# A change to a kernel

A Trainium2 kernel in raw Bass. Each change is traced through the code before it is run; then its result is given, and at the end why.

## The inputs

From the reference program:

~~~python
D_MODEL = 1024
BATCH = 1
SEQ = 1024
DEPTH = 2
DEC_BATCH = 8
DEC_SEQ = 8
PAST_LEN = 1024
PAGE_SIZE = 128
HEAD_DIM = 64
N_EVEN = (DEPTH + 1) // 2
N_ODD = DEPTH // 2
NSA_HEADS = 8
NSA_KV = 2
NSA_REP = NSA_HEADS // NSA_KV
CMP_STRIDE = 16
CMP_BLOCK = 2 * CMP_STRIDE
CMP_HIDDEN = 2 * HEAD_DIM
SEL_BLOCK = 64
N_SELECT = 16
WINDOW = 512
Q_BLOCK = 128
ROPE_DIM = HEAD_DIM // 4
ROPE_THETA = 500000.0
RWKV_HEADS = 8
RWKV_WIDTH = RWKV_HEADS * HEAD_DIM
LORA_W = 64
LORA_A = 64
LORA_G = 128
RWKV_GN_EPS = 64e-5
GLA_HEADS = 4
GLA_DK = D_MODEL // 2 // GLA_HEADS
GLA_DV = D_MODEL // GLA_HEADS
GLA_RANK = 16
GLA_TAU = 16.0
GLA_CHUNK = 64
D_FF = ((8 * D_MODEL // 3 + 255) // 256) * 256
NSA_Q = NSA_HEADS * HEAD_DIM
NSA_KVW = 3 * 2 * NSA_KV * HEAD_DIM
NSA_IN = NSA_Q + NSA_KVW + 3 * NSA_HEADS
RWKV_IN = 3 * RWKV_WIDTH + LORA_W + LORA_A + LORA_G
EVEN_IN = NSA_IN + RWKV_IN
MIX_WIDTH = NSA_Q + RWKV_WIDTH
GLA_KW = GLA_HEADS * GLA_DK
GLA_VW = GLA_HEADS * GLA_DV
~~~

The reference program's inputs, by name, type and shape:

~~~text
x_prompt: float32 [1, 1024, 1024]
x_sample: float32 [8, 8, 1024]
cache_nsa_kv: float32 [1, 80, 128, 4, 2, 64]
cache_nsa_win: float32 [1, 8, 512, 2, 2, 64]
state_rwkv: float32 [1, 8, 8, 64, 64]
state_rwkv_shift: float32 [1, 8, 1792]
state_gla: float32 [1, 8, 4, 128, 256]
page_table: int32 [8, 8]
norm_mix: float32 [2, 1024]
norm_ffn: float32 [2, 1024]
w_in_even: float32 [1, 1024, 3096]
nsa_qnorm: float32 [1, 64]
nsa_knorm: float32 [1, 3, 64]
cmp_w1: float32 [1, 2, 32, 64, 128]
cmp_w2: float32 [1, 2, 128, 64]
cmp_pe: float32 [1, 2, 32, 64]
rwkv_mu: float32 [1, 1792]
rwkv_w0: float32 [1, 512]
rwkv_wB: float32 [1, 64, 512]
rwkv_a0: float32 [1, 512]
rwkv_aB: float32 [1, 64, 512]
rwkv_gB: float32 [1, 128, 512]
rwkv_kk: float32 [1, 512]
rwkv_ka: float32 [1, 512]
rwkv_rk: float32 [1, 8, 64]
rwkv_ln_w: float32 [1, 512]
rwkv_ln_b: float32 [1, 512]
w_out_even: float32 [1, 1024, 1024]
w_in_odd: float32 [1, 1024, 3088]
gla_gate_up: float32 [1, 16, 512]
gla_gate_b: float32 [1, 512]
gla_norm: float32 [1, 256]
w_out_odd: float32 [1, 1024, 1024]
ffn_gate: float32 [2, 1024, 2816]
ffn_up: float32 [2, 1024, 2816]
ffn_down: float32 [2, 2816, 1024]
~~~

## The kernel

This version passes the check below. Parts that the changes do not touch are left out, as marked.

~~~python
from contextlib import ExitStack
import numpy as np
import concourse.bass as bass
from concourse import mybir
F32 = mybir.dt.float32
F32R = mybir.dt.float32r
I32 = mybir.dt.int32
BF16 = mybir.dt.bfloat16
ALU = mybir.AluOpType
ACT = mybir.ActivationFunctionType
AX = mybir.AxisListType.X
ds = bass.ds
P = 128
D = 1024
KT = D // P
# ... lines 16 to 81 left out
    def next(self, engine, n=1):
# ... lines 83 to 85 left out
class Signal(Counted):
    def __init__(self, nc, ctx, name):
        Counted.__init__(self, ctx.enter_context(nc.semaphore(name)))
def signals(nc, ctx, prefix, listed):
    return names(**{n: Signal(nc, ctx, prefix + n) for n in listed.split()})
def allocate(nc, ctx):
# ... lines 92 to 100 left out
    low = ctx.enter_context(nc.sbuf_tensor("resid_low", [P, KT, TOK], F32R))
    g = names(nc=nc, param=param, col=col, resid=resid, resid_low=low, mean=sb("mean", [P, P]))
# ... lines 103 to 111 left out
def allocate_mixer(g, ctx, shapes):
# ... lines 113 to 124 left out
    if layer == 0:
        ctx.enter_context(g.nc.sbuf_tensor("act_place", [P, KT, TOK], F32))
# ... lines 127 to 154 left out
FF_SEMS = "early high both " \
# ... lines 156 to 166 left out
def output_and_feed_forward(g, layer, act_in, waiting, held, w_out, gain, w_gate, w_up, w_down, hid, const_size, resid_from, resid_to, win_to, win_from):
# ... lines 168 to 170 left out
    with ExitStack() as ctx:
        def at(n, offset, shape, dt=F32):
            with ExitStack() as own:
                if offset:
                    own.enter_context(nc.sbuf_tensor(f"{name}{n}_before", [P, offset], F32))
                return own.enter_context(nc.sbuf_tensor(name + n, shape, dt))
# ... lines 177 to 214 left out
        early, high, both = (Counted(x) for x in (fs.early, fs.high, fs.both))
# ... lines 216 to 338 left out
        def _(pool):
            def low_out(i):
                pool.wait_ge(hi, i + 1)
                k = 2 if i == 0 else 0
                if k:
                    early.mark(pool.tensor_tensor(wl[0][:, 0:k, :], loaded(0)[:, 0:k, :], wh[0][:, 0:k, :].bitcast(F32), ALU.subtract))
                pool.tensor_tensor(wl[i % 2][:, k:KT, :], loaded(i)[:, k:KT, :], wh[i % 2][:, k:KT, :].bitcast(F32), ALU.subtract).then_inc(lo, 1)
# ... lines 346 to 435 left out
        def _(act):
# ... lines 437 to 506 left out
            for k in range(begun):
                if layer == 1:
                    act.wait_ge(g.acts_here[k], 16)
                high.mark(act.activation(ah[k][:, :], act_in[:, k, :], ACT.Copy))
            high_out(0)
            for k in range(begun, KT):
# ... lines 513 to 516 left out
                high.mark(act.activation(ah[k][:, :], act_in[:, k, :], ACT.Copy))
# ... lines 518 to 613 left out
        def _(dve):
            def subtract(to, x, y):
                return dve.tensor_tensor(to, x, y, ALU.subtract)
# ... lines 617 to 629 left out
            def set_difference(j):
                subtract(block_sum(j, 4), half(j, 1), half(j, 0))
            def set_sums(j):
# ... lines 633 to 636 left out
                dve.scalar_tensor_tensor(a(3), a(4), own, a(6), ALU.mult, ALU.subtract)
                dve.drain()
                dve.scalar_tensor_tensor(a(2), half(j + 4, 0), other, a(3), ALU.mult, ALU.add).then_inc(sums_ready, 1)
            def third_sum(j):
                dve.scalar_tensor_tensor(block_sum(j, 5), half(j, 1), gain[:, j:j + 1], block_sum(j, 6), ALU.mult, ALU.subtract)\
                   .then_inc(sums_ready, 1)
            def opening(j, s):
                dve.wait_ge(set_high[s], j + 1)
                to, high = set_of(j, 1, s), set_of(j, 0, s).bitcast(F32)
                if s in (0, 1, 4):
                    t = j + 4 * (s == 1)
                    x = block_sum(j, 4) if s == 4 else half(t, 0)
                    m = dve.scalar_tensor_tensor(to, x, gain[:, t:t + 1], high, ALU.mult, ALU.subtract)
                else:
                    m = subtract(to, block_sum(j, s), high)
                m.then_inc(set_low[s], 1)
            def next_set(p, s):
                for x, (a, z) in enumerate(zone_parts(p)):
                    dve.wait_ge(set_high[s], 4 + 2 * p + x + 1)
                    m = subtract(part(sets, a, z, 1, s), part(sets_raw, a, z, 1, s), part(sets, a, z, 0, s).bitcast(F32))
                m.then_inc(set_low[s], 1)
            def quarter_sums(n):
# ... lines 659 to 664 left out
                subtract(to[2], a21, a11)
                dve.drain()
                subtract(to[0], a11, to[1])
                dve.drain()
                dve.tensor_tensor(to[3], a12, to[0], ALU.add).then_inc(summed, 1)
            def low_quarters(n, f):
# ... lines 671 to 673 left out
                subtract(ql[f][:, 0:k, :], x, qh[f][:, 0:k, :].bitcast(F32)).then_inc(quarter_low[f], 1)
            def low_sum(n, i):
                k = len(zones(n))
                dve.wait_ge(sum_high, 4 * n + i + 1)
                subtract(sl[:, i, 0:k, :], sum_of(n, i), sh[:, i, 0:k, :].bitcast(F32)).then_inc(sum_low, 1)
# ... lines 679 to 703 left out
            def turn(i):
# ... lines 705 to 709 left out
                subtract(turned[:, 2, :], quarter(ups, 1), quarter(ups, 0))
                subtract(turned[:, 3, :], quarter(ups, 1), quarter(ups, 3))
                dve.drain()
                subtract(turned[:, 1, :], turned[:, 2, :], quarter(ups, 3))
# ... lines 714 to 718 left out
            for k in range(KT):
                high.next(dve)
                if layer == 1 and k == 5:
                    dve.wait_ge(lo, 2)
                both.mark(subtract(al[k][:, :], act_in[:, k, :], ah[k][:, :].bitcast(F32)))
# ... lines 724 to 857 left out
def nsa_project(g, d, rw, c):
# ... lines 859 to 865 left out
    with ExitStack() as ctx:
# ... lines 867 to 983 left out
        def _(dve):
# ... lines 985 to 1006 left out
            for t, R in tiles:
# ... lines 1008 to 1033 left out
                dve.tensor_tensor(v[:, :, 0:8], rot[0:R, 0], rot[0:R, 1], ALU.subtract)
# ... lines 1035 to 1727 left out
def rwkv_mix(g, d, late):
    nc = g.nc
    with ExitStack() as ctx:
# ... lines 1731 to 1740 left out
        b = names(
# ... lines 1742 to 1757 left out
            low=sb("low", [P, 4, 64]), lowi=sb("lowi", [P, 4, 64]),
# ... lines 1759 to 1773 left out
def rwkv_mixed(dve, g, b, i, x, out):
# ... lines 1775 to 1777 left out
    dve.tensor_tensor(o8[:, :, 1:8], x8[:, :, 0:7], x8[:, :, 1:8], ALU.subtract)
    dve.tensor_tensor(o8[:, :, 0:1], b.shift[:, i, :].unsqueeze(2), x8[:, :, 0:1], ALU.subtract)
# ... lines 1780 to 1782 left out
def rwkv_features(g, d, b, s, w_here, small, st_here, sq, rs):
# ... lines 1784 to 1791 left out
    with nc.Block() as block:
# ... lines 1793 to 1899 left out
        def _(dve):
            ar = lambda which: b.ar[0][:, :, which, :]
            chunked = lambda x: x.rearrange("p (c t) -> p c t", t=64)
            def mixed(x):
# ... lines 1904 to 1907 left out
                dve.tensor_tensor(out[:, 1:NP], y[:, 0:NP - 1], y[:, 1:NP], ALU.subtract)
# ... lines 1909 to 1941 left out
            s.decay_read.mark(dve.tensor_tensor(b.e[:, :], b.cum[:, :], b.lw_[:, :], ALU.subtract))
            s.a_ready.next(dve)
            dve.tensor_scalar(scratch, b.a[:, :], 1.0, col("ka"), ALU.subtract, ALU.mult)
# ... lines 1945 to 1965 left out
def rwkv_heads(g, d, b, s, w_here, st_here, stored, y_stored, filled, taken):
# ... lines 1967 to 2011 left out
    with nc.Block() as block:
# ... lines 2013 to 2033 left out
        def _(pool):
            for j in range(1, 4):
# ... lines 2036 to 2040 left out
                spared.mark(pool.tensor_scalar(b.spare[j % 2], b.a[:, :], 1.0, g.col["ka"][:, j:j + 1], ALU.subtract, ALU.mult))
        @block.tensor
        def _(pe):
# ... lines 2044 to 2067 left out
            def inverse(j, i, level):
# ... lines 2069 to 2081 left out
                for q in range(0, n if level < 6 else 0, 2):
# ... lines 2083 to 2088 left out
                    if level < last:
                        for c, f, to in tiles:
                            pe.matmul(g.ps[to, c % 2, at:at + 64], b.low[f, c, :], up_[f, c, 0, :], start=True, stop=True)
                    for c, f, to in tiles:
                        mm = pe.matmul(g.ps[to, c % 2, at + 64:at + P], b.lowi[f, c, :], up_[f, c, 1, :] if level else g.id2[f, :], start=True, stop=True)
                    if level < last:
                        for c, f, to in tiles:
                            mm = pe.matmul(g.ps[to, 5 + c % 2, at // 2:at // 2 + 64], up_[f, c, 0, :], b.low[f, c, :], start=True, stop=True)
# ... lines 2097 to 2329 left out
        def _(act):
# ... lines 2331 to 2428 left out
            def lower(i, level):
# ... lines 2430 to 2434 left out
                if level < last:
                    s.lowered.mark(act.activation(by_parity(b.low, n), lower_of(n), ACT.Copy))
# ... lines 2437 to 2457 left out
        def _(dve):
            def masks(j, i):
# ... lines 2460 to 2466 left out
                dve.tensor_tensor(b.low[:, 0:n, :], g.ps[:, 6, 0:64 * n].rearrange("p (c t) -> p c t", t=64), over(below), ALU.mult)
                dve.drain()
                dve.tensor_tensor(b.lowi[:, 0:n, :], b.low[:, 0:n, :], over(g.id2), ALU.add)
# ... lines 2470 to 2472 left out
            def inverse(j, i, level):
# ... lines 2474 to 2478 left out
                if level < 6:
                    s.powers.next(dve)
                    if level < last:
                        dve.tensor_copy(by_parity(up_[:, :, :, :].rearrange("p c x t -> p c (x t)"), n), upper_of(n))
                        s.lowered.next(dve)
                        m = dve.tensor_tensor(b.lowi[:, 0:n, :], b.low[:, 0:n, :], g.id2.unsqueeze(1).to_broadcast([P, n, 64]), ALU.add)
# ... lines 2485 to 2519 left out
            def mix(j, what, step):
# ... lines 2521 to 2523 left out
                if step == 0:
                    for c in range(3):
                        consumed(dve, j, f"{what}{c}")
                    dve.tensor_tensor(out[:, 1:NP], x[:, 0:NP - 1], x[:, 1:NP], ALU.subtract)
# ... lines 2528 to 2536 left out
            def beside(j, x):
# ... lines 2538 to 2569 left out
                if j == 0:
# ... lines 2571 to 2573 left out
                    if x == 8:
                        dve.drain()
                        summed.mark(dve.tensor_tensor(b.lw_[:, :], b.cum[:, :], b.lw_[:, :], ALU.subtract))
# ... lines 2577 to 2619 left out
                if j < 2:
# ... lines 2621 to 2623 left out
                    if x == 35:
                        dve.drain()
                        summed.mark(dve.tensor_tensor(b.lw_[:, :], b.cum[:, :], b.lw_[:, :], ALU.subtract))
# ... lines 2627 to 2654 left out
GLA_SLOTS = 3
def gla_units():
    return ["G"] + [x + str(n) for n in range(4) for x in (("K", "Q", "A", "B") if n == 0 else ("K", "Q", "A", "B", "R", "S"))] + ["R", "S"]
def gla_mix(g, d, const_size):
    nc = g.nc
    with ExitStack() as ctx:
# ... lines 2661 to 2664 left out
        with ExitStack() as first:
            first.enter_context(nc.sbuf_tensor("gl_norm_before", [P, const_size - here_size + 2 * TOK + 16], F32))
# ... lines 2667 to 2672 left out
        b = names(
            stage=two("stage", [P, KT, P]), high=sb("high", [P, GLA_SLOTS, KT, P], F32R), low=sb("low", [P, GLA_SLOTS, KT, P], F32R),
# ... lines 2675 to 2682 left out
        s = names(filled=sem("filled"), taken_a=sem("taken_a"), taken_d=sem("taken_d"), cleared=sem("cleared"), high_done=sem("high_done"), low_done=sem("low_done"))
# ... lines 2684 to 2687 left out
    return b.stage
def gla_heads(g, d, b, s, signal, here, first_here, small, st_here, st_stored, st8_stored, o_stored, rs):
# ... lines 2690 to 2694 left out
    first = "G0 K0 Q0 G1 L0 K1 G2 L1 L2 K2 Q1 Q2 V0 V1 V2 V3 V4 V5 V6 V7 V8 F0 F1 F2 F3 F4 F5 F6 F7 F8"
    middle = ("S0 L0 L1 L2 S1 K0 K1 N0 N1 S2 K2 N2 N3 N4 Q0 S3 Q1 Q2 S4 V0 V1 S5 V2 V3 S6 V4 V5 S7 V6 S8 V7 S9 V8 R0 "
              "R1 F0 F1 R2 F2 F3 R3 F4 F5 R4 F6 F7 F8 R5")
# ... lines 2698 to 2720 left out
        if n >= 4:
            consumed(eng, *order[n - 4])
    def outer_bank(h, t):
        return 2 if h == 3 and t == 9 else 0
    def gate_of(h, y):
        return (b.q, b.k)[y][:, :] if h == 3 else b.gate[:, y, :]
    rows = lambda t: P if t < 8 else NS
    units = gla_units()
    unit = {}
    for h in phases:
        n = h + 1
        if h < 0:
            unit[h, "G"] = units.index("G")
        if n < 4:
            for kind, name in (("K", "K"), ("Q", "Q"), ("V", "A")):
                unit[h, kind] = units.index(f"{name}{n}")
        if 0 <= h < 4:
            unit[h, "R"] = units.index(f"R{h + 1}") if h < 3 else len(units) - 2
    def weights(u):
        name, to = units[u], b.stage[u % 2]
        n = int(name[1]) if len(name) > 1 else 4
        if name == "G":
            return to[:, :, 64:80], d.w_gla_gd
        if name[0] in "QK":
            return to[:, :, :], d.w_gla_qk[n + 4 * (name[0] == "K")]
        if name[0] in "AB":
            o = P * (name[0] == "B")
            return to[:, :, :], d.w_gla_v[n, :, :, o:o + P]
        return to[:, :, :], d.w_gla_r[2 * (n - 1) + (name[0] == "S")]
    def used(eng, u):
        name = units[u]
        n = int(name[1]) if len(name) > 1 else 4
        if name == "G":
            full(eng, -1, "G2")
        elif name[0] in "KQ":
            full(eng, n - 1, name[0] + "2")
        elif name[0] in "AB":
            full(eng, n - 1, "V8")
        else:
            full(eng, n - 1, "R2" if name[0] == "R" else "R5")
    def next_units(h, x):
        first_of = 6 * h + 5
        listed = {(-1, "G2"): [3], (-1, "K2"): [4], (-1, "Q2"): [5], (-1, "V8"): [6, 7]}
        if h >= 0 and h < 3:
            listed |= {(h, "K2"): [first_of + 3], (h, "Q2"): [first_of + 4], (h, "V8"): [first_of + 5, first_of + 6],
                       (h, "R2"): [first_of + 7], (h, "R5"): [first_of + 8] if h < 2 else []}
        return [u for u in listed.get((h, x), []) if u < len(units)]
    with nc.Block() as block:
        @block.sync
        def _(sp):
            sp.wait_ge(s.cleared, 1)
            for u in range(2):
                sp.dma_start(*weights(u)).then_inc(first_here[u], 16)
            sp.dma_start(b.up[64:80, :], d.gate_up).then_inc(small, 16)
            sp.dma_start(g.const[:, :], d.const[:, 0:g.const.shape[1]]).then_inc(g.const_here, 16)
            sp.dma_start(b.st8[:, :, :], d.sgla[0]).then_inc(st_here, 16)
            for h in phases:
                q = h - 1
                if 0 <= q < 3:
                    consumed(sp, h, "N4")
                    sp.dma_start(d.gla_out[:, 2 * q:2 * q + 2, :], b.gate[:, :, :]).then_inc(o_stored, 16)
                if h == 3:
                    full(sp, 3, "R5")
                    sp.wait_ge(s.low_done, len(units))
                    for t in range(2):
                        sp.dma_start(b.stage[t][:, :, :], d.w_out_odd[OUT_ORDER[t]]).then_inc(g.out_here[t], 16)
                    for k in range(6):
                        if k % 2 == 0:
                            sp.wait_ge(o_stored, 16 * (k // 2 + 1))
                        sp.dma_start(g.act[:, k, :], d.gla_out[:, k, :]).then_inc(g.acts_here[k], 16)
                if 0 <= h < 4:
                    state.next(sp, 16)
                    sp.dma_start(d.gl_p[h], b.st[:, h, :]).then_inc(st_stored, 16)
                    state.next(sp, 2)
                    sp.dma_start(d.gl_s[h], b.st8[:, :, :]).then_inc(st8_stored, 16)
                if 0 <= h < 3:
                    sp.wait_ge(st8_stored, 16 * (h + 1))
                    sp.dma_start(b.st8[:, :, :], d.sgla[h + 1]).then_inc(st_here, 16)
            sp.wait_ge(st_stored, 64)
            sp.wait_ge(st8_stored, 64)
# ... lines 2801 to 2819 stand in the diff
                for x in sequence(h):
                    if x == "F8":
                        pool.wait_ge(keys.sem, n + 1)
                        if n:
                            pool.wait_ge(o_ready.sem, 9 * n)
                        qe8_ready.mark(pool.tensor_tensor(b.qe8[:, :, :], b.qe[n % 2][:, NP:TOK].unsqueeze(1).to_broadcast([P, NB, NS]), g.bcol, ALU.mult))
                        consumed(pool, h, "F8")
                        if n:
                            pool.wait_ge(outer.sem, 10 * n)
# ... lines 2829 to 2835 stand in the diff
                mm.then_inc(s.filled, 1)
            xh, xl = g.act_high, g.resid_low
            split = lambda u: (b.high[:, u % GLA_SLOTS, :, :], b.low[:, u % GLA_SLOTS, :, :])
            def dense(h, x, u, c, out, opening=False):
                o, n = CH[c]
                wh, wl = split(u)
                free(pe, h, x)
                pe.wait_ge(s.low_done, u + 1)
                for k in range(KT):
                    if opening:
                        norm.normed.next(pe)
                    for i, (w, act) in enumerate(((wh, xh), (wl, xh), (wh, xl))):
                        mm = pe.matmul(out[:, 0:n], w[:, k, :], act[:, k, o:o + n], start=(k == 0 and i == 0), stop=(k == KT - 1 and i == 2))
                done(mm)
            def values(h, x, t, out):
                u = unit[h, "V"]
                i = u % GLA_SLOTS
                wh, wl = b.high[:, i:i + 2, :, :], b.low[:, i:i + 2, :, :]
                tok = slice(t * P, t * P + P) if t < 8 else slice(TOK - P, TOK)
                free(pe, h, x)
                pe.wait_ge(s.low_done, u + 2)
                for k in range(KT):
                    for j, (act, w) in enumerate(((xh, wh), (xh, wl), (xl, wh))):
                        mm = pe.matmul(out[:, 0:256].rearrange("p (a n) -> p a n", a=2), act[:, k, tok], w[:, :, k, :],
                                       start=(k == 0 and j == 0), stop=(k == KT - 1 and j == 2))
                done(mm)
            def products_out(h, t):
                v, at, qe = b.v, b.at, b.qe[h % 2]
                out = g.ps[:, 2 + (9 * h + t) % 2, 0:256]
                if 9 * h + t >= 2:
                    o_out.next(pe)
                if t < 8:
                    two = [slice(64 * c, 64 * c + 64) for c in range(2)]
                    for hr in two:
                        pe.matmul(out[hr, :], at[hr, t, :], v[hr, t, :], start=True, stop=False)
                    for c, hr in enumerate(two):
                        mm = pe.matmul(out[hr, :], qe[:, t * P + 64 * c:t * P + 64 * c + 64], b.st[:, (2 * t + c + h) % 4, :], start=False, stop=True)
                else:
                    pe.matmul(out[0:NS, :], at[0:NS, 8, :], v[0:NS, 8, :], start=True, stop=False)
                    pe.wait_ge(st_here, 16 * (h + 1))
                    qe8_ready.next(pe)
                    for r in range(NB):
                        mm = pe.matmul(out[0:NS, :], b.qe8[:, r, :], b.st8[:, r, :], start=False, stop=(r == NB - 1))
                o_ready.mark(mm)
            def step(h, t):
                if t == 0:
                    consumed(pe, h - 1, "F8")
                    consumed(pe, h - 1, "V8")
                if t < 8:
                    if t >= 1:
                        state.next(pe, 2)
                    elif h >= 1:
                        state.next(pe)
                    for c in range(2):
                        hr = slice(64 * c, 64 * c + 64)
                        mm = pe.matmul(g.ps[:, c, 0:256], b.kt[hr, t, :], b.v[hr, t, :], start=True, stop=True)
                    outer.mark(mm)
                    if t >= 1:
                        products_out(h, t - 1)
                if t == 8:
                    state.next(pe, 2)
                    products_out(h, 7)
                    products_out(h, 8)
                    kt8_ready.next(pe)
                if t == 9 and h < 3:
                    state.next(pe)
                if t == 9 and h == 3:
                    o_out.next(pe, 2)
                if t >= 8:
                    for r in range(4 * (t - 8), 4 * (t - 8) + 4):
                        mm = pe.matmul(g.ps[:, outer_bank(h, t) + r % 4 // 2, 256 * (r % 2):256 * (r % 2) + 256], b.kt8[:, r, :], b.v[0:NS, 8, :], start=True, stop=True)
                    outer.mark(mm)
            norm.next_squared.next(pe, KT)
            norm.next_summed.next(pe, KT - 2)
            for c, (o, n) in enumerate(CH):
                pe.matmul(g.ps[:, c, 0:n], g.mean[:, :], g.next_sum[:, o:o + n], start=True, stop=False)
                pe.matmul(g.ps[:, c, 0:n], g.mean[:, :], g.next_square[:, o:o + n], start=False, stop=True).then_inc(norm.mean_ready.sem, 1)
            spare_products(pe, g.ps[:, 7, 0:256], g.mean[:, :], g.next_sum[:, 0:256], 10)
            for h in phases:
                n, q = h + 1, h - 1
# ... lines 2916 to 2960 left out
        def _(act):
# ... lines 2962 to 2979 left out
            def high(u):
                act.wait_ge(*((first_here[u], 16) if u < 2 else (here[u % 2], 16 * (u // 2))))
                if u >= GLA_SLOTS:
                    used(act, u - GLA_SLOTS)
                    act.wait_ge(s.low_done, u - GLA_SLOTS + 1)
                act.activation(b.high[:, u % GLA_SLOTS, :, :], b.stage[u % 2][:, :, :], ACT.Copy).then_inc(s.high_done, 1)
# ... lines 2986 to 2991 left out
            high(0)
            rounded(0, early)
            high(1)
            rounded(0, late)
            high(2)
# ... lines 2997 to 2999 left out
            for h in phases:
                n, q = h + 1, h - 1
                for x in sequence(h):
# ... lines 3003 to 3052 left out
                    for u in next_units(h, x):
                        high(u)
        @block.vector
        def _(dve):
            def took(m):
                m.then_inc(s.taken_d, 1)
            def step(h, t):
                dec = b.dec[h % 2]
                if t == 8:
                    o_ready.next(dve, 2)
                    dve.tensor_tensor(b.st8[:, :, :], b.st8[:, :, :], dec[:, 16:24].unsqueeze(2).to_broadcast([P, NB, 256]), ALU.mult)
                    if h == 3:
                        scale(3)
                    dve.drain()
                outer.next(dve)
                if t < 8:
                    for c in range(2):
                        n = 2 * t + c
                        if c == 1 and t >= 1:
                            o_ready.next(dve)
                        if c == 0 and t == 1 and h >= 1:
                            dve.wait_ge(st_stored, 16 * h)
                        dve.drain()
                        state.mark(dve.scalar_tensor_tensor(b.st[:, (n + 1 + h) % 4, :], b.st[:, (n + h) % 4, :], dec[:, n:n + 1],
                                                            g.ps[:, c, 0:256], ALU.mult, ALU.add))
                if t >= 8:
                    y = b.st8[:, 4 * (t - 8):4 * (t - 8) + 4, :].rearrange("p (a q) t -> p a (q t)", q=2)
                    c = outer_bank(h, t)
                    state.mark(dve.tensor_tensor(y, y, g.ps[:, c:c + 2, :], ALU.add))
            def scale(q):
                raw = b.raw[q % 2]
                rooted.next(dve)
                dve.reciprocal(b.root[:, 0:8], b.root[:, 0:8])
                dve.reciprocal(b.root[0:NS, 8:9], b.root[0:NS, 8:9])
                dve.drain()
                for y in range(2):
                    part = raw[:, 4 * y:4 * y + 4, :]
                    scaled.mark(dve.tensor_tensor(part, part, b.root[:, 4 * y:4 * y + 4].unsqueeze(2).to_broadcast([P, 4, 256]), ALU.mult))
                scaled.mark(dve.tensor_scalar(raw[0:NS, 8, :], raw[0:NS, 8, :], b.root[0:NS, 8:9], None, ALU.mult))
            def gated(h, t):
                q = h - 1
                ps = bank(h, f"N{t}")
                if t == 0:
                    consumed(dve, q, "R5")
                full(dve, h, f"N{t}")
                to = b.gate if q < 3 else g.act[:, 6:8, :]
                if t < 4:
                    y, tok = t // 2, slice(512 * (t % 2), 512 * (t % 2) + 512)
                    m = dve.scalar_tensor_tensor(to[:, y, tok], ps, g.col["gn"][:, y:y + 1], gate_of(q, y)[:, tok], ALU.mult, ALU.mult)
                else:
                    for y in range(2):
                        m = dve.scalar_tensor_tensor(to[:, y, NP:TOK], ps[:, NS * y:NS * y + NS], g.col["gn"][:, y:y + 1], gate_of(q, y)[:, NP:TOK],
                                                     ALU.mult, ALU.mult)
                took(m)
            def logs(n):
                dve.drain()
                dve.tensor_scalar(b.kd[:, :], b.cum[:, :], 0.0, None, ALU.min)
                soft.next(dve)
                dve.drain()
                dve.tensor_tensor(b.kd[:, :], b.kd[:, :], b.e[:, :], ALU.subtract)
                dve.drain()
                dve.tensor_scalar(b.kd[:, :], b.kd[:, :], 1.0 / 16.0, None, ALU.mult)
                dve.drain()
                dve.tensor_tensor_scan(b.cum[:, :], g.scan, b.kd[:, :], 0.0, ALU.mult, ALU.add)
                dve.drain()
                cp, cs = b.cum[:, 0:NP].rearrange("p (c t) -> p c t", t=64), b.cum[:, NP:TOK].rearrange("p (c t) -> p c t", t=8)
                for i, (a, z) in enumerate(((31, 3), (63, 7))):
                    dve.tensor_copy(b.ref[:, i, 0:16].unsqueeze(2), cp[:, :, a:a + 1])
                    dve.tensor_copy(b.ref[:, i, 16:24].unsqueeze(2), cs[:, :, z:z + 1])
            def shifts():
                dve.drain()
                for i, sign, to in ((0, 1, b.qs), (0, -1, b.ks), (1, -1, b.kd)):
                    for lo, hi, size in ((0, NP, 64), (NP, TOK, 8)):
                        x = b.cum[:, lo:hi].rearrange("p (c t) -> p c t", t=size)
                        y = to[:, lo:hi].rearrange("p (c t) -> p c t", t=size)
                        r = b.ref[:, i, 0:16] if lo == 0 else b.ref[:, i, 16:24]
                        r = r.unsqueeze(2).to_broadcast([P, (hi - lo) // size, size])
                        m = dve.tensor_tensor(y, x, r, ALU.subtract) if sign > 0 else dve.tensor_tensor(y, r, x, ALU.subtract)
                shifted.mark(m)
            def weighted(h, n):
                exped.next(dve)
                consumed(dve, h, "Q2")
# ... lines 3135 to 3140 stand in the diff
                dve.drain()
# ... lines 3142 to 3147 stand in the diff
                    if k >= 1:
# ... lines 3149 to 3154 stand in the diff
                n, q = h + 1, h - 1
                for x in sequence(h):
                    kind, t = x[0], int(x[1])
                    if kind == "S":
                        step(h, t)
                    if x == "S0" and q >= 0:
                        scale(q)
                    if kind == "N":
                        gated(h, t)
                    if kind == "L":
                        o, m = CH[t]
                        full(dve, h, x)
# ... lines 3167 to 3172 stand in the diff
                    if x == "V1":
                        weighted(h, n)
                    if x == "S9" and 0 <= h < 3:
                        dve.memset(b.st[:, (h + 1) % 4, :], 0.0)
                    if kind == "F":
                        R = rows(t)
                        full(dve, h, x)
                        if t == 0 and n >= 1:
                            dve.wait_ge(o_ready.sem, 9 * n)
                        dve.tensor_tensor(b.at[0:R, t, :], bank(h, x)[0:R, 0:64], (g.upto if t < 8 else g.upto8)[0:R, :], ALU.mult)
                        took(dve.tensor_copy(b.kt[0:R, t, :], bank(h, x)[0:R, P:2 * P]))
def program(nc, d, shapes):
    const_size = sum(int(np.prod(v[1:])) for v in shapes.values())
    with ExitStack() as ctx:
        g = allocate(nc, ctx)
        g.spilled = nc.dram_tensor("spilled_tokens", (P, KT, TOK), F32, kind="Internal").ap()
        g.parked = nc.dram_tensor("parked_tokens", (P, KT, TOK), F32, kind="Internal").ap()
        hid = nc.dram_tensor("hidden_sets", (PAIRS, 7, P, HALF), F32, kind="Internal").ap()
        load_inputs(g, d)
        for layer in range(2):
            g.layer = layer
            with ExitStack() as mixer:
                m = allocate_mixer(g, mixer, shapes if layer == 0 else {n: shapes[n] for n in GLA_CONST})
                m.norms = 2 * layer
                held = None
                if layer == 0:
                    with ExitStack() as nsa:
                        with ExitStack() as late:
                            rw = rwkv_mix(m, d, late)
                            nsa_layer_buffers(m, nsa)
                            c = compress_buffers(m, nsa)
                            nsa_project(m, d, rw, c)
                        nsa_compress(m, d, c)
                        sample_buffers(m, nsa)
                        nsa_prompt(m, d)
                        nsa_sample(m, d)
                else:
                    m.ff_ids = g.ff_ids
                    held = gla_mix(m, d, const_size)
            if layer == 0:
                used = set(nc.free_semaphores)
                g.ff_sems = feed_forward_signals(nc, ctx)
                g.ff_ids = sorted(used - set(nc.free_semaphores))
            g.norms = 2 * layer + 1
            output_and_feed_forward(g, layer, m.act, d.rwkv_out, held, (d.w_out_even, d.w_out_odd)[layer],
                                    g.col["ffn"][:, KT * layer:KT * layer + KT], d.wg[layer], d.wu[layer], d.wd[layer], hid, const_size, (d.x, g.spilled)[layer], (g.spilled, d.y)[layer], d.win_rows, d.cache_win_rows)
        finish_stores(g)
def finish_stores(g):
    with g.nc.Block() as block:
        @block.sync
        def _(sp):
            sp.wait_ge(g.window_copied, NB * 16)
            sp.wait_ge(g.resid_stored, 2 * KT * 16)
def pack(inp):
    inp = {k: np.asarray(v) for k, v in inp.items()}
    out = {}
    def weight(w, n):
        a, b = w.shape
        return np.ascontiguousarray(w.reshape(a // P, P, b // n, n).transpose(2, 1, 0, 3))
    def column(v):
        return v.reshape(-1, P).T
    x = np.concatenate([inp["x_prompt"].reshape(NP, D), inp["x_sample"].reshape(NS, D)])
    out["x"] = np.ascontiguousarray(x.T.reshape(KT, P, TOK).transpose(1, 0, 2))
    out["const"] = np.concatenate([v.reshape(P, -1) for v in _constants().values()], axis=1)
    w = inp["w_in_even"][0]
    q = w[:, 0:512].reshape(D, 2, 4, HD).transpose(0, 2, 1, 3).reshape(D, 512)
    kv = w[:, 512:1280].reshape(D, 3, 2, P)
    nsa = np.concatenate([q, kv[:, :, 0].reshape(D, 384), kv[:, :, 1].reshape(D, 384), w[:, 1280:1304]], axis=1)
    out["w_nsa"] = np.ascontiguousarray(nsa.reshape(KT, P, NSAW).transpose(1, 0, 2))
    order = np.concatenate([np.arange(1536, 1792)] + [np.arange(P) + 512 * s + P * j for j in range(4) for s in range(3)])
    out["w_rwkv"] = weight(w[:, 1304:][:, order], P)
    out["qk_gain"] = np.concatenate([np.tile(inp["nsa_qnorm"][0], 8), np.tile(inp["nsa_knorm"][0][:, None, :], (1, 2, 1)).reshape(-1)])
    out["cmp_w1"] = np.ascontiguousarray(inp["cmp_w1"][0].reshape(2, 16, P, P).transpose(2, 0, 1, 3))
    out["cmp_w2"] = np.ascontiguousarray(inp["cmp_w2"][0].transpose(1, 0, 2))
    out["cmp_pe"] = np.ascontiguousarray(inp["cmp_pe"][0].reshape(2, 16, P).transpose(2, 0, 1))
    cache = inp["cache_nsa_kv"][0]
    out["cache_cmp"] = np.ascontiguousarray(cache[:, :, 0:2].reshape(80, 64, 2, 2, 2, HD).transpose(0, 2, 5, 3, 4, 1).reshape(80, P, 4, 64))
    out["cache_slc"] = np.ascontiguousarray(np.concatenate([cache[:, :, 2].reshape(80, P, P).transpose(0, 2, 1), cache[:, :, 3].reshape(80, P, P)], axis=2))
    win = inp["cache_nsa_win"][0].reshape(NB, 4, P, 2, P)
    out["cache_win"] = np.ascontiguousarray(np.concatenate([win[:, :, :, 0].transpose(0, 3, 1, 2), win[:, :, :, 1].transpose(0, 2, 1, 3)], axis=3))
# ... lines 3253 to 3302 left out
~~~

## The check

Each version is built for the chip and then run in the instruction-level simulator with its race detector on. The run must end, and the outputs must be finite and agree with the reference within bounds. A version can fail by a data race, a semaphore race, a deadlock, NaN or inf, wrong values, a read of memory that it has not written, or a refusal by the build. The simulator fills memory that was never written with NaN and refuses most reads of bytes that still belong to an earlier tile. The race detector takes semaphore waits and drains, with what follows from them, as order. Queue order serves between TensorE's matmuls and transposes, except in the row-tile case below; on another engine it does not order a compute instruction's write after an earlier compute instruction's read, whatever the distance. It also counts as data races, when nothing orders them, two engines on one PSUM bank and 32-partition quadrant, reads included; two matmuls from different row tiles of one tiling mode into one bank and quadrant; and two Pool instructions in which different Q7 cores both read or both write the same 16 partitions, the cores being counted from each operand's start partition. A wait on an engine's compute instruction covers its earlier compute instructions. Most reads of SBUF or PSUM bytes last written under another tensor's name are refused, padding included.

## Change 1, to the kernel above

~~~diff
--- before.py
+++ after.py
@@ -2801,19 +2801,14 @@
             sp.wait_ge(o_stored, 48)
         @block.gpsimd
         def _(pool):
-            def low(u):
-                pool.wait_ge(s.high_done, u + 1)
-                if u >= GLA_SLOTS:
-                    used(pool, u - GLA_SLOTS)
-                pool.tensor_tensor(b.low[:, u % GLA_SLOTS, :, :], b.stage[u % 2][:, :, :], b.high[:, u % GLA_SLOTS, :, :].bitcast(F32), ALU.subtract)\
-                    .then_inc(s.low_done, 1)
+            def load_behind(u):
                 if u + 2 < len(units):
                     pool.wait_ge(s.low_done, u + 1)
                     pool.dma_start(*weights(u + 2)).then_inc(here[u % 2], 16)
             clear_signals(pool, g.ff_ids)
             pool.memset(b.stage[0][:, :, :], 0.0).then_inc(s.cleared, 1)
             for u in range(GLA_SLOTS):
-                low(u)
+                load_behind(u)
             pool.wait_ge(g.const_here, 32)
             for h in phases:
                 n = h + 1
@@ -2829,7 +2824,7 @@
                         kt8_ready.mark(pool.tensor_tensor(b.kt8, b.kt[0:NS, 8, :].unsqueeze(1).to_broadcast([NS, NB, P]),
                                                           g.brow[0:NS, :].unsqueeze(2).to_broadcast([NS, NB, P]), ALU.mult))
                     for u in next_units(h, x):
-                        low(u)
+                        load_behind(u)
         @block.tensor
         def _(pe):
             def done(mm):
@@ -3135,6 +3130,16 @@
                 for src, to in ((b.q, b.qs), (b.k, b.ks), (b.k, b.kd), (b.q, b.qe[n % 2][:, :])):
                     m = dve.tensor_tensor(to, to, src[:, :], ALU.mult)
                 keys.mark(m)
+            def low(u):
+                dve.wait_ge(s.high_done, u + 1)
+                if u >= GLA_SLOTS:
+                    used(dve, u - GLA_SLOTS)
+                dve.tensor_tensor(b.low[:, u % GLA_SLOTS, :, :], b.stage[u % 2][:, :, :], b.high[:, u % GLA_SLOTS, :, :].bitcast(F32), ALU.subtract)\
+                   .then_inc(s.low_done, 1)
+            def lows(h, x):
+                if x in ("F0", "F1"):
+                    return next_units(h, "V8")[int(x[1]):int(x[1]) + 1]
+                return next_units(h, x) if x != "V8" else []
             for c, (o, n) in enumerate(CH):
                 dve.wait_ge(norm.root_ready.sem, 3 * g.norms + c + 1)
                 dve.reciprocal(rs[:, c, 0:n], rs[:, c, 0:n])
@@ -3142,6 +3147,10 @@
                 if c == 0:
                     dve.wait_ge(g.resid_stored, 16 * KT)
                 for k in range(KT + 1):
+                    if c == 0 and k == 2:
+                        low(0)
+                    if c == 0 and k == KT - 1:
+                        low(1)
                     if k < KT:
                         signal.drafted.mark(dve.scalar_tensor_tensor(b.draft[:, k, 0:n], g.resid[:, k, o:o + n], gain[:, k:k + 1], rs[:, c, 0:n],
                                                                      ALU.mult, ALU.mult))
@@ -3149,6 +3158,8 @@
                         signal.rounded.next(dve)
                         norm.normed.mark(dve.tensor_tensor(g.resid_low[:, k - 1, o:o + n], b.draft[:, k - 1, 0:n],
                                                            g.act_high[:, k - 1, o:o + n].bitcast(F32), ALU.subtract))
+                if c == 0:
+                    low(2)
             dve.wait_ge(g.const_here, 32)
             dve.memset(b.st[:, 0, :], 0.0)
             for h in phases:
@@ -3167,6 +3178,8 @@
                         if t == 0 and n >= 1:
                             dve.wait_ge(exped.sem, n)
                         took(dve.tensor_scalar(b.cum[:, o:o + m], bank(h, x)[:, 0:m], g.col["gb"][:, n:n + 1], None, ALU.add))
+                    for u in lows(h, x):
+                        low(u)
                     if x == ("N4" if h in (1, 2) else "K2"):
                         logs(n)
                         shifts()
~~~

### Trace

1. Hunks in the diff's order.
 - Pool: `low(u)` becomes `load_behind(u)`. The `high_done` wait, `used(pool, ...)` and the subtract into `b.low` go; the `low_done` wait and the DMA into `b.stage[u % 2]` stay.
 - Pool phase loop: the call is renamed.
 - DVE: new `low(u)`, touching `b.stage`, `b.high`, `b.low`, `high_done` and `low_done`, and `lows(h, x)`, which moves the "V8" units to "F0" and "F1".
 - DVE opening: `low(0)` before k = 2, `low(1)` before k = 7, both at c = 0.
 - DVE opening: `low(2)` after c = 0.
 - DVE phase loop: `low` for each of `lows(h, x)`, ahead of `logs`.

2. Operands. The subtract has two SBUF inputs from partition 0, shape [128, 8, 128], and an F32R output. DVE already subtracts an F32 tensor and a bitcast F32R one into F32R `g.resid_low`. All operands start in one quadrant, so the hazard the Trainium skill's VectorE page ties to two SBUF inputs in different quadrants does not arise. No buffer is added.

3. Does every unit get exactly one `low`, in order? `units` has 1 + 4 + 18 + 2 = 25 entries. The opening gives 0, 1, 2. Phase -1 gives G2:3, K2:4, Q2:5, F0:6, F1:7. Phase 0 gives K2:8, Q2:9, F0:10, F1:11, R2:12, R5:13. Phase 1 gives 14 to 19. Phase 2 gives 20 to 23, then R2:24, and R5 is empty. In the middle string, F0 and F1 come after V8 and before R2. The order rises without a gap, so `low_done` = u + 1 still means unit u, and SP's wait for `len(units)` = 25 is met.

4. Is the stage refill still ordered after ACT's read, now that Pool does not wait on `high_done`? DVE waits `s.high_done, u + 1` before the subtract that increments `low_done`, and Pool waits `s.low_done, u + 1` before the DMA. Both reads of `b.stage[u % 2]` precede the DMA by that chain. For u = 0, the zero padding goes memset, `cleared`, SP's DMA, `first_here[0]`, ACT, `high_done`, DVE. The bytes are written and ordered.

5. Are `b.low` and `b.high` safe on reuse? Slot 0 is rewritten at u = 3 after `used(dve, 0)`, which waits for G2. At u = 6, `used(dve, 3)` waits for full(-1, "V8"), the last PE read of A0. At u = 12, unit 9 is R1, and `used` waits for full(0, "R2"). At u = 13, unit 10 is S1, waiting for full(0, "R5"). At u = 24, unit 21 is R3, waiting for full(2, "R2"). ACT rewrites `b.high` only after `s.low_done, u - GLA_SLOTS + 1`, so DVE's read is over. PE waits `s.low_done, u + 1` (or `u + 2` in `values`) before reading. No pair on these buffers is left open.

6. Can a wait be met by different increments? `low_done` now rises only on DVE, whose subtracts are in order. Each `here[u % 2]` DMA is issued after the low of unit u, which followed the landing of that parity's earlier load, so two loads never share a semaphore in flight. `clear_signals(pool, g.ff_ids)` names feed-forward signals, which were allocated in the outer context and are still held, so they are distinct from `low_done`.

7. Does the opening close a cycle? `high(0)` is ACT's first listed step here and needs `first_here[0]`; DVE's `low(0)` can finish. `high(1)` stands behind `rounded(0, early)`. Before `low(1)` at k = 7, DVE has issued dblock 0 to 6, so a hang needs `early` to contain index 7. The lines that define `early` and `late` are left out. `high(1)` standing between two parts suggests that index 7 is in `late`, but this is not shown. `low(2)` needs `high(2)`, behind `rounded(0, late)`; by then all eight dblock are issued. Its stage load comes from `load_behind(0)`, which waits only for `low_done` 1.

8. Phase -1, DVE at G2: `low(3)` needs `high(3)`, which needs the load issued after `low(1)`, full G2 and `low_done` 1. PE's G2 needs an item four places back and inputs of c = 2, and DVE issued its part of those inputs before the phase loop. At K2, `low(4)` comes before `logs(0)` and `shifts()`. Would ACT wait for `shifted` before its `high(4)`? ACT's item bodies are left out, so only an exp placed within K2 or earlier would hang. DVE uses `exped` only at V1, and also before L0 for n >= 1, which leaves Q1 or later as room. At Q2, `low(5)` follows `shifts()` and is free of that question.

9. V8, F0 and F1 in phase -1. ACT at V8 runs `high(6)` (load issued after `low(4)`) and `high(7)` (load issued after `low(5)`, plus full V8 and `low_done` 5). Neither needs F0. DVE does `low(6)`, then F0, and takes its bank; then `low(7)` and F1. Pool, blocked at V8 in `load_behind(7)` until `low_done` 8, owes PE nothing before its F8 work, and DVE reaches F1 without it. This closes.

10. Middle phase, h = 0. At K2, PE needs `state` only through S1's updates for its S2 step, and DVE has issued those. `high(8)` needs the load after `low(6)` and full(0, "K2"). At Q2, PE's S3 needs DVE's S2, already passed; the four-back item is N3, consumed before. At F0, `low(10)` needs `high(10)`, whose load followed `low(8)`. R3 to R5 use unit 10, so they wait for `low_done` 11, given at F0, ahead of R3. At R2, `high(12)` needs the load after `low(10)`, then full R2, and PE's R2 sits after F1. At R5, `low(13)` needs full(0, "R5"); the F consumers all precede it on DVE.
 For h = 1 and 2, `logs` is at N4, later than K2; ACT would need `shifted` after N4 in any case.

11. Did Pool's removed waits order its other work? The `qe8` write waits for `keys` n + 1 and `o_ready` 9n, and reads `b.qe` after `keys`. The `kt8` write follows `consumed(pool, h, "F8")` and `outer` 10n. Those waits cover producers and old readers without `used(pool, ...)`.

12. DVE neighbours. `low` writes only `b.low`, which no other DVE instruction in this block reads, and reads bytes that no DVE instruction writes. So no added drain is needed before `logs`, which starts with one. In the phase loop the F items issue their `took` after `low`, so at F0 and F1 a PE bank is released only once `low` is done.

13. Weighing. Unit order, slot reuse, stage refill and `low_done` ownership all close. What remains is two placements against unprinted ACT lines: `low(1)` against `early`, and K2's `low` against ACT's exp. Both would be deadlocks, and the printed lines show neither. The riskiest new access is Pool's DMA over `b.stage`, which no longer waits for ACT directly; `dve.wait_ge(s.high_done, u + 1)` before the `low_done` increment closes it. The forecast is that the version passes, with a hang as the chief alternative.

Verdict before the run: it passes the check (chance of passing: 82 in 100).

### Result

The version passed the check. It also gave the right result on a Trainium2 chip.

## Why change 1 passed

A near version failed with a data race:

~~~text
RaceCondition: Single-core race (core 0)
WRITE(gl_stage1) without proper synchronization with prior op READ(gl_stage1) which is DVE instruction #2553, but this WRITE is only synchronized with DVE instructions through #2548. The current op is SDMA packets on SWDGE queue 0 (qPoolDynamic) engines 0,1,2,3,4,5,6,7,8,9,10,11,12,13,14,15 (#109 on engine 0).
Prior Instruction I-30452 : DVE TensorTensor wait:S[gl_filled]>=48 out=[dt.float32r@gl_low_set+2048:[[3072, 128], [1, 1024]]] in=[dt.float32@gl_stage1_set:[[1024, 128], [1, 1024]], dt.float32@gl_high_set+2048:[[3072, 128], [1, 1024]]] op=AluOpType.subtract  update:S[gl_low_done]++1
[cut]
~~~

From that version to this one:

~~~diff
--- before.py
+++ after.py
@@ -3138,6 +3138,6 @@
                    .then_inc(s.low_done, 1)
             def lows(h, x):
-                if x in ("F1", "F4"):
-                    return next_units(h, "V8")[x == "F4":][:1]
+                if x in ("F0", "F1"):
+                    return next_units(h, "V8")[int(x[1]):int(x[1]) + 1]
                 return next_units(h, x) if x != "V8" else []
             for c, (o, n) in enumerate(CH):
~~~

The change could most easily have broken on the meaning of `low_done`. It is a plain count, and Pool refills a stage on it alone: `pool.wait_ge(s.low_done, u + 1)`, then the DMA of unit u + 2 into the buffer that unit u used. This is sound only if DVE performs the lows in unit order. The line `if x in ("F0", "F1"):` in `lows` keeps that order. Both items precede R2 in `middle`, so phase 0, from F0 on, gives 10, 11, 12, 13.

The near version used F1 and F4. R2 stands between them, so DVE did unit 10 at F1, unit 12 at R2 and unit 11 only at F4. The low of 12 raised the count to 12, which satisfied Pool's wait for unit 11. Pool could then load unit 13 into `gl_stage1` without being ordered after the low of unit 11, which reads it.

The message fits. The read takes `gl_stage1_set` into `gl_low_set+2048`, which is slot 2 = 11 % 3. Its wait `S[gl_filled]>=48` matches `used(dve, 8)`, the full of V8 in phase 0: 30 fills in phase -1 and 18 more. The unsynchronized write is a Pool-queue DMA. The unit numbers are worked out from the code; the message names the buffers and instructions. The deciding rule comes from the code: a counted wait names unit u only when increments come in unit order.

The trace in hindsight. The forecast was right. Step 3 decided it: it listed the units through every phase and noted that F0 and F1 come before R2. Steps 4 and 6 tied that order to the refill.

Step 10 is false where it says, for h = 0, "the four-back item is N3". The near run's `gl_filled>=48` at V8 leaves 18 fills for L, K, Q and V (3 + 3 + 3 + 9), so phase 0 has no N items; four back from Q2 is K1. The conclusion there does not suffer.

Steps 7 and 8 rested on left-out ACT lines: whether `early` holds index 7, and where ACT waits for the shifts. The simulator pass shows that neither placement deadlocks there, and the chip run also ended correctly.

To carry over. When counted work moves to another engine and is spread over a schedule, list the unit numbers in the order the new engine issues them in each phase, and check that no later unit's increment can satisfy the wait that frees an earlier unit's buffer.
